# A change to a kernel

A Trainium2 kernel in raw Bass. Each change is traced through the code before it is run; then its result is given, and at the end why.

## The inputs

From the reference program:

~~~python
D_MODEL = 1024
BATCH = 1
SEQ = 256
DEPTH = 1
DEC_BATCH = 8
DEC_SEQ = 8
PAST_LEN = 2048
PAGE_SIZE = 128
D_MIX = D_MODEL
D_CONV = D_MIX // 2
D_HGRN = D_MIX - D_CONV
CONV_WIDTH = 3
CONV_GROUPS = 8
HGRN_EXPAND = 128
HGRN_HEADS = D_HGRN // HGRN_EXPAND
DK = HGRN_EXPAND
DV = D_HGRN // HGRN_HEADS
CHUNK = 64
N_EXPERTS = 32
TOP_K = 4
D_FF = D_MODEL
SWIGLU_LIMIT = 7.0
SWIGLU_ALPHA = 1.702
EPS = 1e-6
D_PROJ = 3 * D_CONV + 4 * D_HGRN
kernel_name = "hybrid_shortconv_hgrn2_moe_step"
_drawn_inputs = setup_inputs
def setup_inputs(seed: int = 0) -> dict:
    key = jax.random.key(seed)
    ks = jax.random.split(key, 24)
    nrm = lambda k, s, sc: jax.random.normal(k, s, jnp.float32) * sc
    return {
        "x_prompt": nrm(ks[0], (BATCH, SEQ, D_MODEL), 1.0),
        "x_sample": nrm(ks[1], (DEC_BATCH, DEC_SEQ, D_MODEL), 1.0),
        "state_conv": nrm(ks[2], (DEPTH, DEC_BATCH, CONV_WIDTH - 1, D_CONV), 1.0),
        "state_hgrn": nrm(ks[3], (DEPTH, DEC_BATCH, HGRN_HEADS, DK, DV), 0.3),
        "lb_logits": nrm(ks[4], (DEPTH + 1, D_HGRN), 0.5),
        "norm_mix_w": 1.0 + nrm(ks[5], (DEPTH, D_MODEL), 0.02),
        "w_in": nrm(ks[6], (DEPTH, D_MODEL, D_PROJ), D_MODEL ** -0.5),
        "conv_w": nrm(ks[7], (DEPTH, CONV_WIDTH, D_CONV), CONV_WIDTH ** -0.5),
        "conv_b": nrm(ks[8], (DEPTH, D_CONV), 0.01),
        "gnorm_w": 1.0 + nrm(ks[9], (DEPTH, D_HGRN), 0.02),
        "w_out": nrm(ks[10], (DEPTH, D_MIX, D_MODEL), D_MIX ** -0.5),
        "norm_ffn_w": 1.0 + nrm(ks[11], (DEPTH, D_MODEL), 0.02),
        "router_w": nrm(ks[12], (DEPTH, D_MODEL, N_EXPERTS), D_MODEL ** -0.5),
        "router_b": nrm(ks[13], (DEPTH, N_EXPERTS), 0.01),
        "w_gate": nrm(ks[14], (DEPTH, N_EXPERTS, D_MODEL, D_FF), D_MODEL ** -0.5),
        "b_gate": nrm(ks[15], (DEPTH, N_EXPERTS, D_FF), 0.01),
        "w_up": nrm(ks[16], (DEPTH, N_EXPERTS, D_MODEL, D_FF), D_MODEL ** -0.5),
        "b_up": nrm(ks[17], (DEPTH, N_EXPERTS, D_FF), 0.01),
        "w_down": nrm(ks[18], (DEPTH, N_EXPERTS, D_FF, D_MODEL), D_FF ** -0.5),
        "b_down": nrm(ks[19], (DEPTH, N_EXPERTS, D_MODEL), 0.01),
        "final_norm_w": 1.0 + nrm(ks[20], (D_MODEL,), 0.02),
    }
def setup_inputs(seed=0):
    import zlib
    import numpy as np
    out = dict(_drawn_inputs(seed))
    spreads = {}
    factors = {'b_gate': 8.0, 'b_up': 22.028, 'b_down': 8.0, 'final_norm_w': 8.622}
    for name, (base, spread) in spreads.items():
        noise = np.random.default_rng([zlib.crc32(name.encode()), seed]).standard_normal(out[name].shape)
        drawn = base * np.exp(spread * noise) if base else spread * noise
        out[name] = __import__('jax').numpy.asarray(drawn.astype(out[name].dtype))
    for name, factor in factors.items():
        out[name] = (out[name] * factor).astype(out[name].dtype)
    return out
~~~

## The kernel

This version passes the check below. Parts that the changes do not touch are left out, as marked.

~~~python
import concourse.bass as bass
from concourse import mybir
from contextlib import ExitStack
def hybrid_shortconv_hgrn2_moe_step(nc, A):
    f32, bf16, u8 = mybir.dt.float32, mybir.dt.bfloat16, mybir.dt.uint8
    i32, u32 = mybir.dt.int32, mybir.dt.uint32
    ALU, ACT, AX = mybir.AluOpType, mybir.ActivationFunctionType, mybir.AxisListType
    D = 1024
    KT = D // 128
    NP, NSEQ, LS = 256, 8, 8
    NT = NP + NSEQ * LS
    TOK = [(0, 128), (128, 128), (256, 64)]
    NH = 4
# ... lines 14 to 26 left out
        special = (L_S0, L_S0 + 1, L_S0 + NR, L_S0 + NR + 1, L_BIAS, L_BIAS + 1)
        return 16 * sum(1 for q in range(L % NR, L + 1, NR) if q not in special)
    UNITS = ([("f", h) for h in range(NH)] + [("q", h) for h in range(NH)]
             + [("i", c, b) for c in range(2) for b in range(2)] + [("i", 0, 2)] + [("g", h) for h in range(NH)]
             + [("cg", c) for c in range(NH)] + [("vc", c) for c in range(NH)] + [("bg", c) for c in range(NH)])
# ... lines 32 to 38 stand in the diff
        SCHED.append(u)
        for _ in range(int(n == 6) if n < 8 else 1 + n % 2):
            if left:
                SCHED.append(left.pop(0))
    SCHED += left
    LGB = [5, 0, 1]
    def load_done(L):
        for kind, (l0, _) in W_CHUNK.items():
            if l0 <= L < l0 + 2:
                return 1 + (UIDX[(kind, 0, 2)] if kind == "i" else UIDX[(kind, 2 * (L - l0) + 1)])
    ctx = ExitStack()
    with ctx:
        def sb(name, shape, dt=f32):
            return ctx.enter_context(nc.sbuf_tensor(name, shape, dt))
        def sem(name):
            return ctx.enter_context(nc.semaphore(name))
        ring = sb("ring", [128, NR, 2048])
        x = sb("x", [128, 3, D])
        R1 = sb("R1", [128, 5120])
        R2 = sb("R2", [128, 2560])
        R3 = sb("R3", [128, 4608])
        R4 = sb("R4", [128, 2632])
        def view(region, at, pattern=None, **kw):
            n = 1
            for v in kw.pop("shape"):
                n *= v
            ap = region[:, at:at + n]
            return ap.rearrange(pattern, **kw) if pattern else ap
# ... lines 67 to 79 stand in the diff
        v = view(R3, 3072, "p (b d) -> p b d", shape=(3, 512), b=3)
        rowScale = view(R3, 0, "p (b t) -> p b t", shape=(3, 128), b=3)
# ... lines 82 to 88 stand in the diff
        ga, gs, gu, gt, xgs, xgT, hidT, yrest, hid = [view(R3, 512 * n, shape=(512,)) for n in range(9)]
        ysb = R1[:, 4608:5120].bitcast(bf16).rearrange("p (s d) -> p s d", s=2)
        ysb = [ysb[:, 0, :], ysb[:, 1, :], R4[:, 2240:2496].bitcast(bf16)]
        cv = view(R4, 0, "p (c t) -> p c t", shape=(4, NT), c=4)
        u = view(R4, 1280, "p (c t) -> p c t", shape=(4, NT + 2 + 2 * NSEQ), c=4)
        junk = view(R4, 0, shape=(D,))
        bias3 = R4[:, 0:1536].bitcast(bf16).rearrange("p (m d) -> p m d", m=3)
        oh = view(R4, 1536, "p (b k e) -> p b k e", shape=(3, TOPK, E), b=3, k=TOPK)
        PT = R4[:, 1920:1920 + NT].bitcast(bf16).rearrange("p (n t) -> p n t", n=2)
        consts = sb("consts", [128, 128 * 4 + 34 + 8 + 8 + 32])
        ident, tri, ones, iota2 = [consts[:, 128 * n:128 * n + 128] for n in range(4)]
        expCol = consts[:, 512:546]
        roundStart = consts[:, 546:554]
# ... lines 102 to 107 stand in the diff
        gates = sb("gates", [128, 2, 3])
        rw = sb("rw", [128, 8, E])
        rb = sb("rb", [128, E])
        parRows = sb("parRows", [52, 128])
        par = sb("par", [128, 52])
        lbW = sb("lbW", [128, 5, 4])
        lb = sb("lb", [128, 4])
        oml = sb("oml", [128, 4])
        epsT = sb("epsT", [128, 1])
        tail = sb("tail", [128, 4, 18])
# ... lines 118 to 125 left out
        sel = sb("sel", [128, 3, E], bf16)
        posm = sb("posm", [128, 3, E + 1])
        cmax = sb("cmax", [128, 1])
        roundsT = sb("rounds", [128, 1], i32)
        P = sb("P", [128, 3, 2 * SLOTS], bf16)
        eh = sb("eh", [128, 2, SLOTS], bf16)
        ps = ctx.enter_context(nc.psum_tensor("ps", [128, 8, 512], f32))
        ringIn = [sem(f"ring_in{s}") for s in range(NR)]
        xIn = [sem(f"x_in{b}") for b in range(3)]
        constIn, maskInSem, parIn, routerIn, histIn = sem("const_in"), sem("mask_in"), sem("par_in"), sem("router_in"), sem("hist_in")
# ... lines 136 to 141 stand in the diff
        xgMM, gtMM, xgTMM, hidTMM, scatMM = sem("xg_mm"), sem("gt_mm"), sem("xgT_mm"), sem("hidT_mm"), sem("scat_mm")
        unitOut = [sem(f"unit_out{n}") for n in range(2)]
        ssqDone, rootDone, expDone = sem("ssq_done"), sem("root_done"), sem("lbexp_done")
        gSig, crossOut, oSq, oRoot = sem("gsig"), sem("cross_out"), sem("osq"), sem("oroot")
        kTokOut, tailTOut = sem("ktok_out"), sem("tailT_out")
        ssq2Done, root2Done, x2TOut, exDone, partDone = (sem("ssq2"), sem("root2"), sem("x2T_out"), sem("ex_done"),
                                                          sem("part_done"))
        sigDone, xgOut, gtOut, hidTOut = sem("sig_done"), sem("xg_out"), sem("gt_out"), sem("hidT_out")
        finSq, finRoot = sem("fin_sq"), sem("fin_root")
        step = sem("dve_step")
        parOut, scaleDone, hTOut, levOut, kScaled = sem("par_out"), sem("scale_done"), sem("hT_out"), sem("lev_out"), sem("k_scaled")
        f8Out, mixDone, stPOut, stSOut = sem("f8_out"), sem("mix_done"), sem("stp_out"), sem("sts_out")
        x2Done, resid, mxDone, selDone, posOut = (sem("x2_done"), sem("resid"), sem("mx_done"),
                                                         sem("sel_done"), sem("pos_out"))
        h2Parts, roundsDone, histOut, epsOut, maskOut = (sem("h2_parts"), sem("rounds_done"), sem("hist_out"), sem("eps_out"),
                                                         sem("mask_out"))
        prep, gatesDone, aDone, uDone, tDone = sem("prep"), sem("gates_done"), sem("a_done"), sem("u_done"), sem("t_done")
        hidDone, xgTOut, accDone = sem("hid_done"), sem("xgT_out"), sem("acc_done")
        posShift, zeroed, moeDone, finDone, normed = sem("pos_shift"), sem("zeroed"), sem("moe_done"), sem("fin_done"), sem("normed")
        lastMM = sem("last_mm")
        yHigh, yRest, yMid, yLow = sem("y_high"), sem("y_rest"), sem("y_mid"), sem("y_low")
        aloneP, aloneV, aloneT = sem("alone_pool"), sem("alone_dve"), sem("alone_pe")
        warm = sem("warm")
        vSelDone, s0Scaled, tailIn, biasDone, biasPart, biasRest, ehDone = (sem("vsel_done"), sem("s0_scaled"), sem("tail_in"),
                                                                  sem("bias_done"), sem("bias_part"), sem("bias_rest"), sem("eh_done"))
# ... lines 167 to 171 left out
        s0v = s0.rearrange("p (b h) d -> p b h d", h=NH)
        biasRaw = ring[:, L_BIAS % NR:L_BIAS % NR + 2, :].rearrange("p s n -> p (s n)")
        def slot_k(L, cols):
            return ring[:, L % NR, :].rearrange("p (k n) -> p k n", n=cols)
        def later_blocks(ap, l):
            lead = " ".join("abc"[:len(ap.shape) - 1])
# ... lines 178 to 183 stand in the diff
        def further_rounds(eng, one_round):
            rounds = eng.value_load(roundsT[0:1, :], min_val=1, max_val=ROUNDS)
            with eng.If(rounds > 1):
                with eng.Fori(1, ROUNDS) as r:
                    with eng.If(rounds > r):
# ... lines 189 to 197 left out
        def _(sp):
# ... lines 199 to 204 left out
            for b, (t0, n) in enumerate(TOK):
                src = A["x_prompt"][0, t0:t0 + n, :] if b < 2 else A["x_sample"].rearrange("s t d -> (s t) d")
                sp.dma_start(x[0:n, b, :], src).then_inc(xIn[b], 16)
# ... lines 208 to 210 left out
            sp.dma_start(s0, A["state_hgrn"][0].rearrange("b h k v -> k (b h) v")).then_inc(s0In, 16)
# ... lines 212 to 247 left out
            for b, (t0, n) in enumerate(TOK):
# ... lines 249 to 252 left out
            sp.wait_ge(s0Out, 16)
            sp.wait_ge(stOut, 16)
            sp.wait_ge(tailOut, 32)
        @block.gpsimd
        def _(pool):
# ... lines 258 to 275 stand in the diff
                pool.wait_ge(unitOut[n], UNITS_OF[n])
            pool.tensor_copy(tail[:, :, 0:2], u[:, :, NP:NP + 2])
            pool.tensor_copy(tail[:, :, 2:18].rearrange("p c (s w) -> p c s w", w=2),
                             u[:, :, NP + 2:].rearrange("p c (s w) -> p c s w", w=10)[:, :, :, 8:10]).then_inc(tailIn, 1)
# ... lines 280 to 290 left out
            def pick(value, par):
                pool.sem_inc(aloneP, 1)
                pool.tensor_copy(eh[:, par, :], expCol[:, value].broadcast_to([128, SLOTS])).then_inc(ehDone, 1)
# ... lines 294 to 306 left out
        def _(act):
# ... lines 308 to 310 left out
            act.dma_start(maskIn, A["lev_mask"]).then_inc(maskInSem, 16)
            act.wait_ge(epsOut, 1)
            act.activation(st[:, 22:23], epsT[:], ACT.Sqrt).then_inc(warm, 1)
            for b, (t0, n) in enumerate(TOK):
# ... lines 315 to 317 left out
                act.activation(junk[0:n], x[0:n, b, :], ACT.Square, accum_out=st[0:n, b:b + 1]).then_inc(ssqDone, 1)
# ... lines 319 to 323 left out
            for item in SCHED:
                kind = item[0]
                if kind in ("f", "q", "i", "g", "cg"):
                    n = UIDX[item]
                    src = ps[:, n % 2, 0:NT]
                    act.wait_ge(projMM, n + 1)
                    out = unitOut[n % 2]
                if kind == "f":
                    h = item[1]
                    act.activation(fdec[:, h, :], src, ACT.Sigmoid)
                    act.activation(kS[:, h, :], src, ACT.Sigmoid, scale=-1.0).then_inc(out, 1)
                elif kind == "q":
                    act.activation(q[:, item[1], :], src, ACT.Copy).then_inc(out, 1)
                elif kind == "i":
                    _, c, b = item
                    act.wait_ge(maskOut, 1)
# ... lines 340 to 347 stand in the diff
                    act.activation(cv[:, item[1], :], src, ACT.Copy).then_inc(out, 1)
                elif kind == "cross":
                    act.wait_ge(levMM, 2 * (NLEV + 1) + 1)
                    act.activation(sc[:, :, 256:384], ps[:, 6, :].rearrange("p (h t) -> p h t", h=4), ACT.Copy)\
                       .then_inc(crossOut, 1)
# ... lines 353 to 359 stand in the diff
                    act.activation(sc[:, h, 0:NT], ps[:, 6 + h % 2, 0:NT], ACT.Sqrt, bias=epsT[:], scale=1.0 / 128).then_inc(oRoot, 1)
                elif kind == "ktok":
                    act.wait_ge(kTokMM, 1)
# ... lines 363 to 372 stand in the diff
            act.wait_ge(biasIn, 16 * 12)
            act.wait_ge(tailIn, 1)
            act.activation(b3, biasRaw[:, 0:3 * D], ACT.Copy).then_inc(biasPart, 1)
            act.wait_ge(biasRest, 1)
            act.activation(b3[64:128], biasRaw[64:128, 0:3 * D], ACT.Copy).then_inc(biasPart, 1)
            act.wait_ge(biasRest, 2)
            act.activation(b3[96:128], biasRaw[96:128, 0:3 * D], ACT.Copy).then_inc(biasDone, 1)
            act.wait_ge(tailMM, 1)
            act.activation(tailT[0:18, :], ps[0:18, 7, :], ACT.Copy).then_inc(tailTOut, 1)
# ... lines 382 to 385 left out
            def root2(b):
# ... lines 387 to 390 left out
                act.activation(h2f[0:n, b % 2, :], x[0:n, b, :], ACT.Square, accum_out=st[0:n, 9 + b:10 + b]).then_inc(ssq2Done, 1)
# ... lines 392 to 394 left out
            def part(b, p):
                n = TOK[b][1]
                act.wait_ge(resid if p else normed, b + 1)
                act.activation(h2p[0:n, p, b, :], h2f[0:n, b % 2, :], ACT.Copy).then_inc(partDone, 1)
# ... lines 399 to 420 left out
            def one_round(r):
                p0, e0 = r * (E + 1), r * E
                def prefetch(m, scattered, par):
                    act.wait_ge(xgMM, m + 1 + START)
                    act.wait_ge(xgTMM, m + START)
                    act.activation(xgs, ps[:, 3, :], ACT.Copy).then_inc(xgOut, 1)
                    act.wait_ge(gtMM, m + 1 + START)
                    act.wait_ge(scatMM, scattered + START)
                    act.activation(PT[:, par, :], ps[:, 5, 0:NT], ACT.Copy).then_inc(gtOut, 1)
                prefetch(p0, e0 * 3, 0)
                with act.Fori(0, BODIES) as it:
                    for j in range(PER_BODY):
# ... lines 433 to 440 left out
                        act.activation(hidT, ps[:, 4, :], ACT.Copy).then_inc(hidTOut, 1)
                        act.wait_ge(wUsed, e * LPE + LPE + START)
                        act.wait_ge(scatMM, e * 3 + 3 + START)
                        act.activation(ysb[0], ps[:, 2, :], ACT.Copy).then_inc(yHigh, 1)
                        act.wait_ge(yRest, e + 1 + START)
                        act.activation(ysb[1], yrest, ACT.Copy).then_inc(yMid, 1)
# ... lines 447 to 450 left out
            for b, (t0, n) in enumerate(TOK):
# ... lines 452 to 454 left out
                act.activation(junk2[0:n], x[0:n, b, :], ACT.Square, accum_out=st[0:n, b:b + 1]).then_inc(finSq, 1)
# ... lines 456 to 459 left out
        def _(dve):
            count = {}
            def did(ins, s=step):
                ins.then_inc(s, 1)
                count[s.name] = count.get(s.name, 0) + 1
                return s, count[s.name]
            def need(*done):
                for s, n in done:
                    dve.wait_ge(s, n)
            credit(dve, posShift, prep, gatesDone, yRest, yLow, aDone, uDone, tDone, hidDone, xgTOut, accDone)
            TT, TS, STT = dve.tensor_tensor, dve.tensor_scalar, dve.scalar_tensor_tensor
# ... lines 471 to 477 left out
            for b, (t0, n) in enumerate(TOK):
                dve.wait_ge(rootDone, b + 1)
                need(did(dve.reciprocal(st[0:n, 6 + b:7 + b], st[0:n, 3 + b:4 + b])))
                TS(rowScale[0:n, b, :], ident[0:n, :], st[0:n, 6 + b:7 + b], None, ALU.mult).then_inc(scaleDone, 1)
# ... lines 482 to 487 left out
            for b, (t0, n) in enumerate(TOK):
                dve.wait_ge(xTMM, b + 1)
                TT(hT[:, :, t0:t0 + n], ps[:, 2 + 2 * b:4 + 2 * b, :].rearrange("p a (k t) -> p (a k) t", t=128)[:, :, 0:n],
                   par[:, NM:NM + 8].unsqueeze(2).broadcast_to([128, 8, n]), ALU.mult).then_inc(hTOut, 1)
            dve.wait_ge(histMM, 1)
            did(dve.tensor_copy(u[:, :, NP + 2:].rearrange("p c (s w) -> p c s w", w=10)[:, :, :, 0:2],
                                ps[:, 1, 0:64].rearrange("p (c s w) -> p c s w", c=4, w=2)), histOut)
            dve.wait_ge(expDone, 1)
            need(did(TT(lbW[:, 3, :], lbW[:, 1, :], lbW[:, 2, :], ALU.add)))
            need(did(dve.reciprocal(lbW[:, 4, :], lbW[:, 3, :])))
            need(did(TT(lb[:], lbW[:, 1, :], lbW[:, 4, :], ALU.mult)))
            need(did(TS(oml[:], lb[:], -1.0, 1.0, ALU.mult, ALU.add)))
            did(dve.tensor_copy(trib[:], tri))
# ... lines 501 to 510 stand in the diff
                if kind in ("f", "g", "vc", "bg"):
                    n = UIDX[item]
                    src = ps[:, n % 2, :]
                if kind == "f":
                    h = item[1]
                    dve.wait_ge(unitOut[n % 2], n // 2 + 1)
                    did(TS(fdec[:, h, :], fdec[:, h, :], oml[:, h:h + 1], lb[:, h:h + 1], ALU.mult, ALU.add))
                    kDone[h] = did(TS(kS[:, h, :], kS[:, h, :], oml[:, h:h + 1], None, ALU.mult), kScaled)
                elif kind == "g":
                    h = item[1]
                    dve.wait_ge(gSig, h + 1)
                    gateDone[h] = did(STT(g[:, h, :], src[:, 0:NT], par[:, GN + h:GN + h + 1], g[:, h, :], ALU.mult, ALU.mult), unitOut[n % 2])
                elif kind == "vc":
# ... lines 524 to 529 left out
                    TT(us[:, :, 2:10], src[:, NP:NT].rearrange("p (s w) -> p s w", w=8),
                       cv[:, c, NP:NT].rearrange("p (s w) -> p s w", w=8), ALU.mult).then_inc(unitOut[n % 2], 1)
                elif kind == "bg":
# ... lines 533 to 538 left out
                    did(TS(cp, u[:, c, 0:NP], w(0), par[:, CB + c:CB + c + 1], ALU.mult, ALU.add))
                    done = did(TS(cs, us[:, :, 0:8], w(0), par[:, CB + c:CB + c + 1], ALU.mult, ALU.add))
                    for j in (1, 2):
                        need(done)
                        did(STT(cp, u[:, c, j:NP + j], w(j), cp, ALU.mult, ALU.add))
                        done = did(STT(cs, us[:, :, j:8 + j], w(j), cs, ALU.mult, ALU.add))
                    dve.wait_ge(projMM, n + 1)
                    need(done)
                    TT(mixT[:, c, :], src[:, 0:NT], cv[:, c, :], ALU.mult).then_inc(unitOut[n % 2], 1)
                elif kind == "lev":
                    _, l, p = item
# ... lines 550 to 563 stand in the diff
                    else:
                        size = 1 << (l - 1)
                        for hh in range(2):
                            m_ = later_blocks(levMask[:, l - 1, :], l)
# ... lines 568 to 575 stand in the diff
                        blk = lambda ap: pairs(ap, p)[:, :, 0:cols].rearrange("p h (b two t) -> p h b two t", two=2, t=size)
                        nb = cols // (2 * size)
                        fv, qv, kv = blk(fdec), blk(qP), blk(kS)
                        shape = [128, 2, nb, size]
                        did(TT(qv[:, :, :, 1, :], qv[:, :, :, 1, :], fv[:, :, :, 0, size - 1:size].broadcast_to(shape), ALU.mult))
                        need(did(TT(kv[:, :, :, 0, :], kv[:, :, :, 0, :], fv[:, :, :, 1, size - 1:size].broadcast_to(shape), ALU.mult)))
                        decayDone[p] = did(TT(fv[:, :, :, 1, size - 1], fv[:, :, :, 1, size - 1], fv[:, :, :, 0, size - 1], ALU.mult), levOut)
                        if l == 3 and p == 1:
                            need(decayDone[0], decayDone[1])
                            did(dve.tensor_copy(f8[:], fdec[:, :, NP + 7:NT:8]), f8Out)
                elif kind == "ss":
                    h = item[1]
# ... lines 588 to 600 stand in the diff
                    did(TT(kS[:, :, 0:128], kS[:, :, 0:128], fdec[:, :, 255:256].broadcast_to([128, 4, 128]), ALU.mult), levOut)
            dve.wait_ge(biasPart, 1)
            b3 = bias3.rearrange("p m d -> p (m d)")
            TT(biasRaw[64:128, 0:3 * D], biasRaw[64:128, 0:3 * D], b3[64:128], ALU.subtract).then_inc(biasRest, 1)
            dve.wait_ge(biasPart, 2)
            dve.wait_ge(biasRest, 1)
            TT(biasRaw[96:128, 0:3 * D], biasRaw[96:128, 0:3 * D], b3[96:128], ALU.subtract).then_inc(biasRest, 1)
            WB = [0, 2, 4]
            def add_mixer(b):
# ... lines 610 to 614 left out
                else:
                    did(TT(x[0:n, b, 0:512], x[0:n, b, 0:512], ps[0:n, WB[b], :], ALU.add))
                    TT(x[0:n, b, 512:1024], x[0:n, b, 512:1024], ps[64:64 + n, WB[b], :], ALU.add).then_inc(x2Done, 1)
            def norm_rows(b):
# ... lines 619 to 627 left out
                TS(h2f[0:n, b % 2, :], x[0:n, b, :], st[0:n, 15 + b:16 + b], None, ALU.mult).then_inc(normed, 1)
            def remainders():
# ... lines 630 to 632 left out
                TT(hf, hf, h2p[:, 0, 0, :], ALU.subtract).then_inc(resid, 1)
# ... lines 634 to 680 left out
            def one_round(r):
# ... lines 682 to 690 left out
                def gathered(m):
                    dve.wait_ge(xgTMM, m + 1 + START)
                    TT(xgT.rearrange("p (c a s) -> p c a s", c=4, a=2),
                       ps[:, 3, :].rearrange("p (c a s) -> p c a s", c=4, a=2),
                       par[:, NG:NG + 8].rearrange("p (a c) -> p c a", a=2).unsqueeze(3).broadcast_to([128, 4, 2, SLOTS]),
                       ALU.mult).then_inc(xgTOut, 1)
                def add_rows(m0, e, par):
                    dve.wait_ge(gatesDone, m0 + START)
                    for b, (t0, n) in enumerate(TOK):
                        dve.wait_ge(scatMM, e * 3 + (b + 1) + START)
                        dve.wait_ge(accDone, e * 3 + b + START)
                        STT(x[0:n, b, :], ps[0:n, 6:8, :].rearrange("p a n -> p (a n)"), gates[0:n, par, b:b + 1], x[0:n, b, :],
                            ALU.mult, ALU.add).then_inc(accDone, 1)
                def split_rows(e):
                    dve.wait_ge(yHigh, e + 1 + START)
                    dve.wait_ge(yMid, e + START)
                    TT(yrest, ps[:, 2, :], ysb[0], ALU.subtract).then_inc(yRest, 1)
                    dve.wait_ge(yMid, e + 1 + START)
                    dve.wait_ge(yRest, e + 1 + START)
                    TT(ysb[2], yrest, ysb[1], ALU.subtract).then_inc(yLow, 1)
# ... lines 711 to 723 left out
                with dve.Fori(0, BODIES) as it:
                    for j in range(PER_BODY):
# ... lines 726 to 730 left out
                        TS(ga, ps[:, 0, :], LIMIT, None, ALU.min).then_inc(aDone, 1)
                        dve.wait_ge(wUsed, e * LPE + 8 + START)
                        TS(gu, ps[:, 1, :], LIMIT, -LIMIT, ALU.min, ALU.max).then_inc(uDone, 1)
                        dve.wait_ge(aDone, e + 1 + START)
                        dve.wait_ge(uDone, e + 1 + START)
                        STT(gt, gu, 1.0, ga, ALU.add, ALU.mult).then_inc(tDone, 1)
# ... lines 737 to 739 left out
                        TT(hid, gt, gs, ALU.mult).then_inc(hidDone, 1)
# ... lines 741 to 746 left out
                TS(posm[:], posm[:], -float(SLOTS), None, ALU.add).then_inc(posShift, 1)
# ... lines 748 to 754 left out
            def final_scale(b):
# ... lines 756 to 758 left out
                STT(yout[0:n, b, :], x[0:n, b, :], st[0:n, 6 + b:7 + b], fnw[0:n], ALU.mult, ALU.mult).then_inc(finDone, 1)
            for b, (t0, n) in enumerate(TOK):
                dve.wait_ge(lastMM, b + 1)
                STT(x[0:n, b, :], ps[0:n, 2 * b:2 * b + 2, :].rearrange("p a n -> p (a n)"), gates[0:n, 1, b:b + 1], x[0:n, b, :],
                    ALU.mult, ALU.add).then_inc(moeDone, 1)
# ... lines 764 to 768 left out
        def _(pe):
            MM, TR = pe.matmul, pe.transpose
# ... lines 771 to 773 left out
            TR(ps[:, 0, 0:52], parRows[:], ident[0:52, 0:52]).then_inc(parMM, 1)
            for b, (t0, n) in enumerate(TOK):
                pe.wait_ge(scaleDone, b + 1)
                for k in range(KT):
                    ins = MM(ps[:, 2 + 2 * b + k // 4, 128 * (k % 4):128 * (k % 4) + n], x[0:n, b, 128 * k:128 * k + 128],
                             rowScale[0:n, b, 0:n], start=True, stop=True)
                ins.then_inc(xTMM, 1)
            pe.wait_ge(histIn, 16)
            for c in range(4):
                ins = TR(ps[:, 1, 16 * c:16 * c + 16], histRows[0:16, 128 * c:128 * c + 128], ident[0:16, 0:16])
# ... lines 784 to 791 stand in the diff
                    l0 = W_CHUNK[kind][0]
                    if n >= 2:
                        pe.wait_ge(unitOut[n % 2], n // 2)
                    if kind == "i":
                        _, c, b = item
# ... lines 797 to 799 left out
                        for k in range(KT):
                            if b < 2:
                                ins = MM(ps[:, n % 2, 0:256], hT[:, k, t0:t0 + nt], slot_k(L, 256)[:, k, :],
                                         start=(k == 0), stop=(k == KT - 1))
                            else:
                                for half in range(2):
                                    ins = MM(ps[64 * half:64 * half + 64, n % 2, 0:256], hT[:, k, t0:t0 + nt],
                                             slot_k(l0 + half, 256)[:, k, :], start=(k == 0), stop=(k == KT - 1))
                    else:
# ... lines 809 to 839 stand in the diff
                    for h in range(NH):
                        ins = MM(ps[:, 6, 128 * h:128 * h + 128], kS[:, h, 0:128], qP[:, h, 128:256], start=True, stop=True)
# ... lines 842 to 866 stand in the diff
                    if h >= 2:
                        pe.wait_ge(oRoot, h - 1)
                    MM(ps[:, 6 + h % 2, 0:NT], ones, sc[:, h, 0:NT], start=True, stop=True).then_inc(ssMM, 1)
                elif kind == "ktok":
                    pe.wait_ge(oRoot, NH)
                    pe.wait_ge(levOut, 2 * (NLEV + 1) + 1)
                    pe.wait_ge(mixDone, 1)
                    for h in range(NH):
# ... lines 875 to 899 stand in the diff
                for c in range(4):
                    ins = TR(ps[0:18, 7, 128 * c:128 * c + 128], tail[:, c, :], ident)
                ins.then_inc(tailMM, 1)
            def wout(b, k_tiles):
# ... lines 904 to 930 left out
            def positions(b):
                t0, n = TOK[b]
                pe.wait_ge(selDone, b + 1)
                for a in range(b):
                    MM(ps[0:n, 5, 128 + E * b:128 + E * b + E], onesb[:, 0:n], sel[:, a, :], start=(a == 0), stop=False)
                ins = MM(ps[0:n, 5, 128 + E * b:128 + E * b + E], trib[0:n, 0:n], sel[0:n, b, :], start=(b == 0), stop=True)
                if b == 2:
                    for a, (_, na) in enumerate(TOK):
                        ins = MM(ps[:, 5, 256:256 + E], onesb[0:na, :], sel[0:na, a, :], start=(a == 0), stop=(a == 2))
                ins.then_inc(posMM, 1)
            pe.wait_ge(mixDone, NH)
            pe.wait_ge(unitOut[0], UNITS_OF[0])
            pe.wait_ge(unitOut[1], UNITS_OF[1])
# ... lines 944 to 954 stand in the diff
            logits(1)
            turn_x2(2)
            logits(2)
            for b in range(3):
# ... lines 959 to 1068 left out
        ("new_hgrn_prompt", (1, 1, 4, 128, 128)), ("new_conv_sample", (1, 8, 2, 512)),
        ("new_hgrn_sample", (1, 8, 4, 128, 128))]
def _constants():
    import numpy as np
    p = np.arange(128)
# ... lines 1074 to 1080 stand in the diff
    lev = [(s // (2 * n) == t // (2 * n)) & (s // n % 2 == 0) & (t // n % 2 == 1) for n in (1, 2, 4, 8, 16, 32, 64)]
    return consts, np.ascontiguousarray(np.stack(lev, axis=1).astype(np.float32))
def kernel(**inputs):
    import numpy as np
    import concourse.bacc as bacc
    from concourse.bass_utils import run_bass_kernel_spmd
    nc = bacc.Bacc("TRN2", target_bir_lowering=False, num_devices=1)
    arrays = {n: np.ascontiguousarray(inputs[n]) for n in _IN}
    arrays["par_rows"] = np.concatenate([np.ascontiguousarray(inputs[n]).reshape(-1, 128) for n in _ROWS])
    fours = np.ascontiguousarray(inputs["norm_ffn_w"]).reshape(2, 128, 4).transpose(0, 2, 1).reshape(8, 128)
# ... lines 1091 to 1094 left out
    for n, shape in _OUT:
# ... lines 1096 to 1099 left out
~~~

## The check

Each version is built for the chip and then run in the instruction-level simulator with its race detector on. The run must end, and the outputs must be finite and agree with the reference within bounds. A version can fail by a data race, a semaphore race, a deadlock, NaN or inf, wrong values, a read of memory that it has not written, or a refusal by the build. The simulator fills memory that was never written with NaN and refuses most reads of bytes that still belong to an earlier tile. The race detector takes semaphore waits and drains, with what follows from them, as order. Queue order serves between TensorE's matmuls and transposes, except in the row-tile case below; on another engine it does not order a compute instruction's write after an earlier compute instruction's read, whatever the distance. It also counts as data races, when nothing orders them, two engines on one PSUM bank and 32-partition quadrant, reads included; two matmuls from different row tiles of one tiling mode into one bank and quadrant; and two Pool instructions in which different Q7 cores both read or both write the same 16 partitions, the cores being counted from each operand's start partition. A wait on an engine's compute instruction covers its earlier compute instructions. Most reads of SBUF or PSUM bytes last written under another tensor's name are refused, padding included.

## Change 1, to the kernel above

~~~diff
--- before.py
+++ after.py
@@ -32,7 +32,8 @@
     UIDX = {u: n for n, u in enumerate(UNITS)}
     UNITS_OF = [(len(UNITS) + 1) // 2, len(UNITS) // 2]
     STEPS = ([("lev", l, p) for l in range(NLEV + 1) for p in range(2)] + [("cross",)] + [("o", h) for h in range(NH)]
-             + [("ss", h) for h in range(NH)] + [("ktok",), ("pause",), ("stp",)] + [("sts", h) for h in range(NH)])
+             + [("ss", h) for h in range(NH)] + [("ktok",), ("pause",), ("stp",)] + [("sts", p) for p in range(2)])
+    STEPS[10:10] = [("s0q", p) for p in range(2)]
     SCHED = []
     left = list(STEPS)
     for n, u in enumerate(UNITS):
@@ -67,13 +68,14 @@
         hT = view(R1, 0, "p (k t) -> p k t", shape=(8, NT), k=8)
         qP = view(R1, 2560, "p (h t) -> p h t", shape=(4, NT), h=4)
         kS = view(R1, 3840, "p (h t) -> p h t", shape=(4, NT), h=4)
-        vSel = [view(R1, at, "p (b d) -> p b d", shape=(8, 128), b=8) for at in (2560, 3584)]
+        vSel = [view(R1, at, "p (b d) -> p b d", shape=(4, 128), b=4) for at in (2560, 3072)]
         h2p = R1[:, 0:4608].bitcast(bf16).rearrange("p (s b d) -> p s b d", s=3, b=3)
         yout = view(R1, 0, "p (b d) -> p b d", shape=(3, D), b=3)
         junk2 = view(R1, 3072, shape=(D,))
         mixT = view(R2, 0, "p (k t) -> p k t", shape=(8, NT), k=8)
         fdec = view(R2, 0, "p (h t) -> p h t", shape=(4, NT), h=4)
         q = view(R2, 1280, "p (h t) -> p h t", shape=(4, NT), h=4)
+        s0qS = view(R2, 1280, "p (a d) -> p a d", shape=(2, 128), a=2)
         fnw = view(R2, 0, shape=(D,))
         g = view(R3, 0, "p (h t) -> p h t", shape=(4, NT), h=4)
         sc = view(R3, 1280, "p (h t) -> p h t", shape=(4, 448), h=4)
@@ -82,7 +84,7 @@
         histRows = view(R3, 3072, shape=(512,))
         maskIn = view(R3, 3584, "p (l t) -> p l t", shape=(NLEV, 128), l=NLEV)
         h2f = view(R3, 0, "p (b d) -> p b d", shape=(2, D), b=2)
-        kTok = view(R3, 1280, "p (n d) -> p n d", shape=(12, 128), n=12)
+        kTok = view(R3, 1280, "p (n d) -> p n d", shape=(10, 128), n=10)
         stP = view(R3, 0, "p (h d) -> p h d", shape=(4, 128), h=4)
         tailT = view(R3, 2560, shape=(512,))
         x2T = view(R3, 3072, "p (k t) -> p k t", shape=(8, 128), k=8)
@@ -102,6 +104,8 @@
         seqMask = consts[:, 554:562]
         expId = consts[:, 562:594]
         levMask = sb("levMask", [128, NLEV, 128], u8)
+        identS = sc[:, 2, 384:448]
+        levMaskS = sc[:, 3, 384:432].bitcast(u8).rearrange("p (l t) -> p l t", l=3)
         trib = sb("trib", [128, 128], bf16)
         onesb = sb("onesb", [128, 128], bf16)
         identb = sb("identb", [128, 128], bf16)
@@ -136,6 +140,7 @@
         s0In, biasIn, fnwIn = sem("s0_in"), sem("bias_in"), sem("fnw_in")
         s0Out, stOut, tailOut, yOut = sem("s0_out"), sem("state_out"), sem("tail_out"), sem("y_out")
         parMM, histMM, xTMM, projMM, levMM, oMM = sem("par_mm"), sem("hist_mm"), sem("xT_mm"), sem("proj_mm"), sem("lev_mm"), sem("o_mm")
+        s0qMM, s0qOut = sem("s0q_mm"), sem("s0q_out")
         ssMM, kTokMM, stPMM, stSMM, tailMM = sem("ss_mm"), sem("ktok_mm"), sem("stp_mm"), sem("sts_mm"), sem("tail_mm")
         woutMM, x2TMM, lgMM, posMM = sem("wout_mm"), sem("x2T_mm"), sem("lg_mm"), sem("pos_mm")
         wUsed = sem("w_used")
@@ -178,6 +183,8 @@
             v = ap.rearrange(f"{lead} (n two t) -> {lead} n two t", two=2, t=1 << (l - 1))
             return v[:, :, 1, :] if len(ap.shape) == 2 else v[:, :, :, 1, :]
         START = 1
+        def bank(h):
+            return 2 + 2 * (h % 2) + h // 2
         def credit(eng, *sems):
             for s in sems:
                 eng.sem_inc(s, START)
@@ -258,18 +265,15 @@
             credit(pool, ehDone)
             pool.dma_start(rw[:], A["router_w"][0].rearrange("(k p) e -> p k e", p=128)).then_inc(routerIn, 16)
             pool.dma_start(rb[:], A["router_b"][0].partition_broadcast(128)).then_inc(routerIn, 16)
+            pool.wait_ge(s0qMM, 2)
+            pool.wait_ge(f8Out, 1)
             for h in range(NH):
-                if h == 0:
-                    pool.wait_ge(oMM, NH)
-                    pool.wait_ge(f8Out, 1)
-                if h == 1:
-                    pool.wait_ge(kTokMM, 1)
-                if h >= 2:
-                    pool.wait_ge(stSMM, h - 1)
-                pool.tensor_tensor(vSel[h % 2][0:64], v[0:64, 2, 128 * h:128 * h + 128].unsqueeze(1).broadcast_to([64, 8, 128]),
-                                   seqMask[0:64, :].unsqueeze(2).broadcast_to([64, 8, 128]), ALU.mult).then_inc(vSelDone, 1)
                 pool.tensor_tensor(s0v[:, :, h, :], s0v[:, :, h, :], f8[:, h, :].unsqueeze(2).broadcast_to([128, 8, 128]),
                                    ALU.mult).then_inc(s0Scaled, 1)
+            pool.wait_ge(oMM, NH)
+            for p in range(2):
+                pool.tensor_tensor(vSel[p], v[:, 2, 128 * p:128 * p + 128].unsqueeze(1).broadcast_to([128, 4, 128]),
+                                   seqMask[:, 0:4].unsqueeze(2).broadcast_to([128, 4, 128]), ALU.mult).then_inc(vSelDone, 1)
             pool.wait_ge(stSOut, NH)
             pool.dma_start(A["new_hgrn_sample"][0].rearrange("b h k v -> k (b h) v"), s0).then_inc(s0Out, 16)
             for n in range(2):
@@ -340,8 +344,7 @@
                     if b < 2:
                         act.activation(v[:, b, 256 * c:256 * c + 256], ps[:, n % 2, 0:256], ACT.Copy).then_inc(out, 1)
                     else:
-                        act.activation(v[0:64, 2, 0:256], ps[0:64, n % 2, 0:256], ACT.Copy)
-                        act.activation(v[0:64, 2, 256:512], ps[64:128, n % 2, 0:256], ACT.Copy).then_inc(out, 1)
+                        act.activation(v[:, 2, 0:256], ps[:, n % 2, 0:256], ACT.Copy).then_inc(out, 1)
                 elif kind == "g":
                     act.activation(g[:, item[1], :], src, ACT.Sigmoid).then_inc(gSig, 1)
                 elif kind == "cg":
@@ -353,7 +356,7 @@
                 elif kind == "o":
                     h = item[1]
                     act.wait_ge(oMM, h + 1)
-                    act.activation(sc[:, h, 0:NT], ps[:, 2 + h, 0:NT], ACT.Square).then_inc(oSq, 1)
+                    act.activation(sc[:, h, 0:NT], ps[:, bank(h), 0:NT], ACT.Square).then_inc(oSq, 1)
                 elif kind == "ss":
                     h = item[1]
                     act.wait_ge(ssMM, h + 1)
@@ -363,10 +366,10 @@
                     act.wait_ge(mixDone, NH)
                     act.activation(kTok[:, 0:8, :].rearrange("p n d -> p (n d)"), ps[:, 6:8, :].rearrange("p a n -> p (a n)"),
                                    ACT.Copy)
-                    act.activation(kTok[0:64, 8:12, :].rearrange("p n d -> p (n d)"), ps[0:64, 2, :], ACT.Copy).then_inc(kTokOut, 1)
+                    act.activation(kTok[:, 8:10, :].rearrange("p n d -> p (n d)"), ps[:, 2, 0:256], ACT.Copy).then_inc(kTokOut, 1)
                 elif kind == "stp":
                     act.wait_ge(stPMM, 1)
-                    act.activation(stP.rearrange("p h d -> p (h d)"), ps[:, 3, :], ACT.Copy).then_inc(stPOut, 1)
+                    act.activation(stP.rearrange("p h d -> p (h d)"), ps[:, 6, :], ACT.Copy).then_inc(stPOut, 1)
             act.wait_ge(stPOut, 1)
             act.dma_start(A["new_hgrn_prompt"][0, 0].rearrange("h k v -> k h v"), stP).then_inc(stOut, 16)
             b3 = bias3.rearrange("p m d -> p (m d)")
@@ -501,10 +504,13 @@
             did(dve.tensor_copy(onesb[:], ones))
             did(dve.tensor_copy(identb[:], ident))
             dve.wait_ge(maskInSem, 16)
+            did(dve.tensor_copy(levMaskS[0:64], maskIn[0:64, 0:3, 0:64]))
+            did(dve.tensor_copy(levMaskS[64:128], maskIn[64:128, 0:3, 64:128]))
+            did(TT(identS, ident[:, 0:64], ident[:, 64:128], ALU.add))
             did(dve.tensor_copy(levMask[:], maskIn), maskOut)
             dve.wait_ge(routerIn, 32)
             did(TT(rw[:], rw[:], par[:, NF:NF + 8].unsqueeze(2).broadcast_to([128, 8, E]), ALU.mult))
-            pairs = lambda ap, p: ap[:, 2 * p:2 * p + 2, :]
+            pairs = lambda ap, p: ap[:, p:NH:2, :]
             kDone, gateDone, decayDone = {}, {}, {}
             for item in SCHED:
                 kind = item[0]
@@ -550,14 +556,14 @@
                     dve.wait_ge(levMM, 2 * l + p + 1)
                     pb = ps[:, 2 + 2 * p:4 + 2 * p, :]
                     tiles = pb[:, :, 0:256].rearrange("p h (b t) -> p h b t", b=2)
-                    smp = pb[0:64, :, 256:320]
+                    smp = ps[:, 2 + 2 * p, 256:320]
                     outT = pairs(sc, p)[:, :, 0:256].rearrange("p h (b t) -> p h b t", b=2)
-                    outS = pairs(sc, p)[0:64, :, 384:448]
+                    outS = sc[:, p, 384:448]
                     if l == 0:
                         did(TT(outT, tiles, ident.unsqueeze(1).unsqueeze(1).broadcast_to([128, 2, 2, 128]), ALU.mult))
-                        need(did(TT(outS, smp, ident[0:64, 0:64].unsqueeze(1).broadcast_to([64, 2, 64]), ALU.mult)))
-                        mq = [UIDX[("q", 2 * p)], UIDX[("q", 2 * p + 1)]]
-                        need(kDone[2 * p + 1])
+                        need(did(TT(outS, smp, identS, ALU.mult)))
+                        mq = [UIDX[("q", p)], UIDX[("q", p + 2)]]
+                        need(kDone[p + 2])
                         for m in mq:
                             dve.wait_ge(unitOut[m % 2], m // 2 + 1)
                         decayDone[p] = did(TT(pairs(qP, p), pairs(q, p), pairs(fdec, p), ALU.mult), levOut)
@@ -568,8 +574,7 @@
                             m_ = m_.unsqueeze(1).broadcast_to([128, 2] + list(m_.shape[1:]))
                             last = did(dve.copy_predicated(later_blocks(outT[:, hh], l), m_, later_blocks(tiles[:, hh], l)))
                         if l <= 3:
-                            m_ = later_blocks(levMask[0:64, l - 1, 0:64], l)
-                            m_ = m_.unsqueeze(1).broadcast_to([64, 2] + list(m_.shape[1:]))
+                            m_ = later_blocks(levMaskS[:, l - 1, :], l)
                             last = did(dve.copy_predicated(later_blocks(outS, l), m_, later_blocks(smp, l)))
                         need(last, decayDone[p])
                         cols = NT if size <= 4 else NP
@@ -588,13 +593,22 @@
                     dve.wait_ge(oRoot, h + 1)
                     need(gateDone[h], did(dve.reciprocal(sc[:, h, 0:NT], sc[:, h, 0:NT])))
                     need(did(TT(g[:, h, :], g[:, h, :], sc[:, h, 0:NT], ALU.mult)))
-                    TT(mixT[:, NH + h, :], ps[:, 2 + h, 0:NT], g[:, h, :], ALU.mult).then_inc(mixDone, 1)
+                    TT(mixT[:, NH + h, :], ps[:, bank(h), 0:NT], g[:, h, :], ALU.mult).then_inc(mixDone, 1)
+                elif kind == "s0q":
+                    p = item[1]
+                    dve.wait_ge(s0qMM, p + 1)
+                    part_ = lambda j: ps[:, 6 + p, 128 * j:128 * j + 128]
+                    need(did(TS(s0qS[:, p, :], part_(0), seqMask[:, 0:1], None, ALU.mult)))
+                    for j in (1, 2):
+                        need(did(STT(s0qS[:, p, :], part_(j), seqMask[:, j:j + 1], s0qS[:, p, :], ALU.mult, ALU.add)))
+                    did(STT(s0qS[:, p, :], part_(3), seqMask[:, 3:4], s0qS[:, p, :], ALU.mult, ALU.add), s0qOut)
                 elif kind == "sts":
-                    h = item[1]
-                    dve.wait_ge(stSMM, h + 1)
-                    dve.wait_ge(s0Scaled, h + 1)
-                    TT(s0v[:, :, h, :], s0v[:, :, h, :], ps[:, 4:6, :].rearrange("p a (b d) -> p (a b) d", d=128), ALU.add)\
-                        .then_inc(stSOut, 1)
+                    p = item[1]
+                    dve.wait_ge(stSMM, p + 1)
+                    dve.wait_ge(s0Scaled, NH)
+                    for half, h in enumerate((p, p + 2)):
+                        TT(s0v[:, :, h, :], s0v[:, :, h, :],
+                           ps[:, 2 + 2 * half:4 + 2 * half, :].rearrange("p a (b d) -> p (a b) d", d=128), ALU.add).then_inc(stSOut, 1)
                 elif kind == "cross":
                     dve.wait_ge(levMM, 2 * (NLEV + 1) + 1)
                     need(decayDone[0], decayDone[1])
@@ -784,8 +798,7 @@
             ins.then_inc(histMM, 1)
             pe.wait_ge(hTOut, 3)
             pe.wait_ge(histOut, 1)
-            beside = None
-            for at, item in enumerate(SCHED):
+            for item in SCHED:
                 kind = item[0]
                 if item in UIDX:
                     n = UIDX[item]
@@ -809,31 +822,29 @@
                         L, half = l0 + item[1] // 2, item[1] % 2
                         pe.wait_ge(ringIn[L % NR], ring_value(L))
                         for k in range(KT):
-                            if beside:
-                                beside(k)
                             ins = MM(ps[:, n % 2, 0:NT], slot_k(L, 256)[:, k, 128 * half:128 * half + 128], hT[:, k, :],
                                      start=(k == 0), stop=(k == KT - 1))
-                        beside = None
                     ins.then_inc(projMM, 1)
                 elif kind == "lev":
                     _, l, p = item
                     if l == 0:
                         for kk in ("f", "q"):
-                            for h in (2 * p, 2 * p + 1):
+                            for h in (p, p + 2):
                                 m = UIDX[(kk, h)]
                                 pe.wait_ge(unitOut[m % 2], m // 2 + 1)
-                        pe.wait_ge(kScaled, 2 * p + 2)
+                        pe.wait_ge(kScaled, p + 3)
                     else:
                         pe.wait_ge(levOut, 2 * (l - 1) + p + 1)
                     src = q if l == 0 else qP
                     cols = (lambda ap: ap) if l == 0 else lambda ap: later_blocks(ap, l)
-                    for hh in range(2):
-                        h = 2 * p + hh
+                    for h in (p, p + 2):
                         for b in range(2):
-                            ins = MM(cols(ps[:, 2 + h, 128 * b:128 * b + 128]), kS[:, h, 128 * b:128 * b + 128],
+                            ins = MM(cols(ps[:, bank(h), 128 * b:128 * b + 128]), kS[:, h, 128 * b:128 * b + 128],
                                      cols(src[:, h, 128 * b:128 * b + 128]), start=True, stop=True)
-                        if l <= 3:
-                            ins = MM(cols(ps[0:64, 2 + h, NP:NT]), kS[:, h, NP:NT], cols(src[:, h, NP:NT]), start=True, stop=True)
+                    if l <= 3:
+                        for half, h in enumerate((p, p + 2)):
+                            ins = MM(cols(ps[64 * half:64 * half + 64, 2 + 2 * p, NP:NT]), kS[:, h, NP:NT], cols(src[:, h, NP:NT]),
+                                     start=True, stop=True)
                     ins.then_inc(levMM, 1)
                 elif kind == "cross":
                     pe.wait_ge(levOut, 2 * (NLEV + 1))
@@ -842,25 +853,30 @@
                     ins.then_inc(levMM, 1)
                 elif kind == "o":
                     h = item[1]
+                    half, p = divmod(h, 2)
                     if h == 0:
                         pe.wait_ge(crossOut, 1)
-                        pe.wait_ge(s0In, 16)
-                    o = ps[:, 2 + h, :]
+                        pe.wait_ge(s0qOut, 2)
+                    o = ps[:, bank(h), :]
                     hv = slice(128 * h, 128 * h + 128)
+                    rows = slice(64 * half, 64 * half + 64)
                     MM(o[:, 0:128], v[:, 0, hv], sc[:, h, 0:128], start=True, stop=False, skip_group_check=True)
                     MM(o[:, 128:256], v[:, 0, hv], sc[:, h, 256:384], start=False, stop=False, skip_group_check=True)
                     MM(o[:, 128:256], v[:, 1, hv], sc[:, h, 128:256], start=False, stop=False, skip_group_check=True)
-                    MM(o[:, NP:NT], v[0:64, 2, hv], sc[0:64, h, 384:448], start=False, stop=False, skip_group_check=True)
-                    def state_part(s, h=h, o=o):
-                        t = NP + LS * s
-                        ins = MM(o[:, t:t + LS], s0v[:, s, h, :], qP[:, h, t:t + LS], start=False, stop=True, skip_group_check=True)
-                        if s == NSEQ - 1:
-                            ins.then_inc(oMM, 1)
-                    if at + 1 < len(SCHED) and SCHED[at + 1] in UIDX:
-                        beside = state_part
-                    else:
-                        for s in range(NSEQ):
-                            state_part(s)
+                    MM(o[:, NP:NT], v[rows, 2, 128 * p:128 * p + 128], sc[rows, p, 384:448], start=False, stop=False,
+                       skip_group_check=True)
+                    MM(o[:, NP:NT], s0qS[rows, p, :], ident[rows, rows], start=False, stop=True, skip_group_check=True)\
+                        .then_inc(oMM, 1)
+                elif kind == "s0q":
+                    p = item[1]
+                    pe.wait_ge(levOut, 2 * 3 + 2)
+                    pe.wait_ge(s0In, 16)
+                    for n in range(4):
+                        half, late = divmod(n, 2)
+                        h, t = p + 2 * half, NP + 32 * late
+                        ins = MM(ps[32 * n:32 * n + 32, 6 + p, :].rearrange("p (b d) -> p b d", b=4), qP[:, h, t:t + 32],
+                                 s0v[:, 4 * late:4 * late + 4, h, :], start=True, stop=True)
+                    ins.then_inc(s0qMM, 1)
                 elif kind == "ss":
                     h = item[1]
                     pe.wait_ge(oSq, h + 1)
@@ -875,25 +891,27 @@
                         for b in range(2):
                             TR(ps[:, 6 + h // 2, 256 * (h % 2) + 128 * b:256 * (h % 2) + 128 * b + 128],
                                kS[:, h, 128 * b:128 * b + 128], ident)
-                    for h in range(NH):
-                        ins = TR(ps[0:64, 2, 128 * h:128 * h + 128], kS[:, h, NP:NT], ident)
+                    for p in range(2):
+                        for half, h in enumerate((p, p + 2)):
+                            ins = MM(ps[64 * half:64 * half + 64, 2, 128 * p:128 * p + 128], kS[:, h, NP:NT], ident, start=True, stop=True)
                     ins.then_inc(kTokMM, 1)
                 elif kind == "stp":
                     pe.wait_ge(kTokOut, 1)
                     pe.wait_ge(mixDone, NH)
                     for h in range(NH):
                         for b in range(2):
-                            ins = MM(ps[:, 3, 128 * h:128 * h + 128], kTok[:, 2 * h + b, :], v[:, b, 128 * h:128 * h + 128],
+                            ins = MM(ps[:, 6, 128 * h:128 * h + 128], kTok[:, 2 * h + b, :], v[:, b, 128 * h:128 * h + 128],
                                      start=(b == 0), stop=(b == 1))
                     ins.then_inc(stPMM, 1)
                 elif kind == "sts":
-                    h = item[1]
-                    pe.wait_ge(vSelDone, h + 1)
-                    if h:
-                        pe.wait_ge(stSOut, h)
-                    for a in range(2):
-                        ins = MM(ps[:, 4 + a, :], kTok[0:64, 8 + h, :],
-                                 vSel[h % 2][0:64, 4 * a:4 * a + 4, :].rearrange("p b d -> p (b d)"), start=True, stop=True)
+                    p = item[1]
+                    pe.wait_ge(vSelDone, p + 1)
+                    if p:
+                        pe.wait_ge(stSOut, 2 * p)
+                    for n in range(4):
+                        rows = slice(32 * n, 32 * n + 32)
+                        ins = MM(ps[:, 2 + n, :], kTok[rows, 8 + p, :], vSel[p][rows].rearrange("p b d -> p (b d)"),
+                                 start=True, stop=True)
                     ins.then_inc(stSMM, 1)
             def tails():
                 pe.wait_ge(tailIn, 1)
@@ -944,11 +962,11 @@
             wout(0, range(KT))
             tails()
             pe.wait_ge(stPOut, 1)
+            pe.wait_ge(stSOut, NH)
             wout(1, range(KT // 2))
             turn_x2(0)
             wout(1, range(KT // 2, KT))
             logits(0)
-            pe.wait_ge(stSOut, NH)
             wout(2, range(KT // 2))
             turn_x2(1)
             wout(2, range(KT // 2, KT))
@@ -1074,7 +1092,7 @@
     slots = np.tile(np.arange(1, 65), 2)
     pick = (p[:, None] % 32 == np.arange(34)[None]) & (p[:, None] // 32 != 1)
     parts = [np.eye(128), p[:, None] < p[None], np.ones((128, 128)), np.broadcast_to(slots, (128, 128)), pick,
-             np.broadcast_to(64 * np.arange(8), (128, 8)), p[:, None] // 8 == np.arange(8)[None],
+             np.broadcast_to(64 * np.arange(8), (128, 8)), p[:, None] // 8 % 4 == np.arange(8)[None],
              np.broadcast_to(np.arange(32), (128, 32))]
     consts = np.ascontiguousarray(np.concatenate([a.astype(np.float32) for a in parts], axis=1))
     s, t = p[:, None], p[None]
~~~

### Trace

1. Hunks in order.
   - STEPS: `sts` becomes two steps, and two `s0q` steps go in at index 10.
   - Views: `vSel` 4×128 at R1 2560 and 3072; new `s0qS` at R2 1280:1536; `kTok` 10 blocks; `identS` and `levMaskS` in spare columns of `sc[:,2]` and `sc[:,3]`.
   - Semaphores `s0qMM` and `s0qOut`; helper `bank(h)`.
   - Pool: scaling of s0 after `s0qMM`, then two `vSel` products.
   - ACT: `v` block 2 on 128 rows, `bank(h)`, `kTok` from bank 2 columns 0:256, `stP` from bank 6.
   - DVE: mask setup, head pairs (p, p+2), stacked samples, `s0q`, `sts`.
   - PE: `beside` removed; `lev`, `o`, `s0q`, `ktok`, `stp`, `sts` changed; `stSOut` wait moved before `wout(1)`. Constant `seqMask` becomes modulo 4.

2. Schedule. There are 29 units and still 32 steps (16+2+1+4+4+3+2). One step follows unit 6 and one follows unit 8; then two follow each odd unit and one each even unit. `lev 0 0` comes after unit 6, which is q2. It now needs q0 and q2, units 4 and 6, so both are issued. `lev 0 1` follows unit 8, after q3 (unit 7). `kScaled` at p+3 asks for 3 and 4, supplied by f2 and f3. `s0q 0` follows unit 14, `s0q 1` unit 15, `cross` unit 19, `o0` unit 20, `o3` unit 22, `ktok` unit 25, `sts0` unit 27 and `sts1` unit 28. ACT has no `s0q` branch and does nothing for it.

3. Do two steps' delay expose fdec to `mixT[:, 0, :]` in bg0 (unit 25), now ahead of `ktok`'s wait on `levOut`? The DVE read of `fdec[:, :, 255:256]` in `cross` needs an order before that write. `ss0`, after unit 23, does `need(gateDone[h], did(dve.reciprocal(...)))`; a wait on that later DVE instruction covers `cross`. Closed by that `need`.

4. Head mapping. `bank` gives heads 0, 1, 2, 3 the banks 2, 4, 3, 5. Pair p owns banks 2+2p and 3+2p, which is `pb`. `outT[:, hh]` is head p+2·hh through `p:NH:2`, matching bank 2+2p+hh. Samples of p go to partitions 0:64 and of p+2 to 64:128 of bank 2+2p, columns 256:320; `smp` reads all 128. Level 0 writes every column before any read. K is 128, so there are no row tiles.

5. Masks. `levMaskS` takes 48 fp32 = 192 bytes = 3·64 u8. Rows 64:128 copy the second diagonal block, equal to the first for block sizes up to 8. `identS` has ones at r = c and r = c+64. The columns, R3 2560:2624 and 3008:3056, lie outside `outS` (p = 0, 1), `cross` (256:384) and Square (0:320). Are these DVE writes ordered before the first read in `lev 0`? The Trainium skill's VectorE page says the drain does not make same-engine read-after-write safe. The DVE waits `levMM`; PE raised it after `kScaled` 3, a DVE increment later than the mask writes. Closed. ACT writes `v` over `maskIn` only after `maskOut`, which follows these copies.

6. `s0q` on PE. `levOut >= 8` is level 3, both pairs; later levels change only columns 0:256 of `qP`, so sample columns are final. For n = 0: head p, tokens 0:32, output partitions 0:32, 4·128 = 512 columns, one bank. For n = 3: head p+2, tokens 32:64, sequences 4:8, partitions 96:128. Banks 6 and 7 were last read for `hT`, and PE waited `hTOut` 3. `s0In` is waited here; the SP lines around its DMA are partly left out.

7. `s0q` on DVE. Row 32n+r belongs to local sequence r//8, and `p // 8 % 4` selects it. Each operation has one PSUM input, and each in-place step is preceded by `need` on the last. `s0qS` overlays q head 0: its level-0 readers are done, since the DVE waits `s0qMM`, which follows `levOut` 8, and `levMM` covered the PE reads. The last STT raises `s0qOut` itself. The DVE's constant wait is in left-out lines, though the DVE already uses `ident` from the same tensor. Bank 6 is rewritten by `cross` only after `levOut` 16, later on DVE than both `s0q` steps.

8. `o`. `divmod(h, 2)` gives (half, p): head 3 is (1, 1), rows 64:128, columns 128:256. `v[:, 2, 0:256]` is filled on all rows, as the unit's two column halves wrote both. The first matmul clears the bank's bits; the sample matmul overwrites columns 256:320 and the identity matmul adds `s0qS`. `ident[rows, rows]` starts at the same partition as `s0qS[rows]`. Do row tiles meet in a bank? Half 0 goes to banks 2 and 4, half 1 to 3 and 5; the other matmuls are full K. No clash.
   `mixT[:, 4]` overwrites `s0qS` in `ss0`, after `oRoot` 1, which follows `ssMM` 1, behind all four `o` on PE. Ordered.

9. Pool. It scales s0 after `s0qMM` 2, which carries `s0In` with it, and `f8Out`. `vSel` ends at R1 3584, inside `qP` (2560:3840) and clear of `kS`. After `oMM` 4 the reads by `s0q` and `cross` are over, and the DVE `qP` writes too through `levOut` 16. `v` was written by ACT before `cross`, so `crossOut` carries it. All Pool operands start at partition 0, in SBUF.

10. `ktok`, `stp`. Bank 2 is written after `mixDone` 1, head 0's reader. `kTok` ends at R3 2560; its overlap with `sc` waits `mixDone` 4. `stp` writes bank 6 after `kTokOut`, and ACT reads it; `tails` uses bank 7 and `wout(0)` the bank-0 pair. PE waits `stPOut` before anything later reuses bank 6.

11. `sts`. Row tile n writes only bank 2+n, so the four row tiles never share a bank. n = 1, p = 0: `kTok` rows 32:64 are head 0, tokens 32:64; bank 3 holds sequences 4:7. DVE takes banks 2:4 for head p and 4:6 for p+2. PE waits `stSOut` 2 before p = 1; the total is 4 = NH. Banks 2 to 5 were freed by `kTokOut` and `mixDone` 4, waited in `stp`. `stSOut` NH now stands before `wout(1)`, which needs banks 2 and 3, and before `logits(0)` in bank 5.

12. Deadlock? The chain is `lev 3`, `s0q` on PE, DVE `s0q`, `o`, Pool `vSel`, `sts0`, DVE `stSOut` 2, `sts1`. PE and DVE follow one SCHED; unit 28 stands between `sts0` and `sts1` on both. `tailIn` follows `stSOut` 4 on Pool, and PE issues `tails` after the loop. No cycle in the printed lines.

13. Nothing fails. The riskiest access is `s0qS` laid over q and under `mixT[:, 4]`, closed by the `s0qMM` and `oRoot` waits. What remains is unseen: the SP lines near the s0 load and builder limits on the stacked operands. The forecast is that it passes.

Verdict before the run: it passes the check (chance of passing: 82 in 100).

### Result

The version passed the check. It also gave the right result on a Trainium2 chip.

## Why change 1 passed

A near version was refused by the build:

~~~text
AssertionError: ran out of SBUF while allocating tensor eh (dt.bfloat16[128, 2, 64]); need 256B, have 64B (base=229280, top=229344)
  line 1113, in kernel: hybrid_shortconv_hgrn2_moe_step(nc, aps)
  line 135, in hybrid_shortconv_hgrn2_moe_step: eh = sb("eh", [128, 2, SLOTS], bf16)
  line 53, in sb: return ctx.enter_context(nc.sbuf_tensor(name, shape, dt))
~~~

From that version to this one (the hunks that bear on the fault; 7 others are left out):

~~~diff
--- before.py
+++ after.py
@@ -105,6 +105,6 @@
         expId = consts[:, 562:594]
         levMask = sb("levMask", [128, NLEV, 128], u8)
-        identS = sb("identS", [128, 64])
-        levMaskS = sb("levMaskS", [128, 3, 64], u8)
+        identS = sc[:, 2, 384:448]
+        levMaskS = sc[:, 3, 384:432].bitcast(u8).rearrange("p (l t) -> p l t", l=3)
         trib = sb("trib", [128, 128], bf16)
         onesb = sb("onesb", [128, 128], bf16)
~~~

Space was where it could most easily break. SBUF was almost full, and the change needs two new constants: `identS`, 64 fp32 or 256 bytes per partition, and `levMaskS`, 3·64 u8 or 192 bytes.

The near version took both with `sb(...)`, 448 bytes more. The last printed SBUF allocation, `eh`, then needed 256 bytes with 64 left: 229280 + 256 = 229536, which is 192 past the top of 229344. The passing version writes `identS = sc[:, 2, 384:448]` and `levMaskS = sc[:, 3, 384:432].bitcast(u8)`, so it allocates no new SBUF; without the 448 bytes `eh` would start at 228832 and fit. The rule, that allocations must end by the top, comes from the message.

The reuse is sound because those columns, R3 2560:2624 and 3008:3056, became free. `outS = sc[:, p, 384:448]` now fills only p = 0 and 1, `cross` fills 256:384 and the Square 0:320; `kTok`, shortened to 10 blocks, ends at R3 2560. `tailT` overwrites the masks only after the levels. The first read of `identS` follows the DVE's `levMM` wait, which PE raises after `kScaled` 3, a DVE increment later than the mask writes.

The trace in hindsight. The forecast was right. Step 5 decided most: it placed `identS` and `levMaskS` in unused columns of `sc` and ordered their first read. Steps 7 to 11 closed the overlays and bank reuse. The phrase "sequences 4:7" in step 11 means 4 to 7 inclusive, which is 4:8 in the notation of step 6. No step formed the space balance that the near version failed; step 13 left "builder limits on the stacked operands" open, and the build now settles that. Steps 6 and 7 rested partly on left-out lines, the s0 load and the DVE's wait for the constants; the pass settles both for the check, and the chip gave the right result.

To carry over. When a change to a nearly full kernel adds small constants, check whether each is a new allocation or a view of existing bytes; for a view, check that the columns are free until its last read and written before its first.
